# A change to a kernel

A Trainium2 kernel in raw Bass. Each change is traced through the code before it is run; then its result is given, and at the end why.

## The inputs

From the reference program:

~~~python
D_MODEL = 1024
BATCH = 1
SEQ = 256
DEPTH = 1
N_META = 16
CHUNK = 128
PAD_FRONT = CHUNK - N_META
D_MIX = D_MODEL
RET_HEADS = 4
RET_DK = D_MIX // 2 // RET_HEADS
RET_DV = D_MIX // 2 // RET_HEADS
MLSTM_HEADS = 4
MLSTM_DH = D_MIX // 2 // MLSTM_HEADS
CONV_K = 5
N_EXPERTS = 16
EC_CAPACITY = 2
D_FF = 128 * ((8 * D_MODEL // 3 + 127) // 128)
ROPE_BASE = 10000.0
EPS = 1e-6
NEG = -1e30
RET_QK = RET_HEADS * RET_DK
RET_V = RET_HEADS * RET_DV
ML_W = MLSTM_HEADS * MLSTM_DH
N_GATES = 4 * MLSTM_HEADS
PROJ_SIZES = (RET_QK, RET_QK, RET_V, RET_V, ML_W, ML_W, ML_W, ML_W, N_GATES)
PROJ_COLS = sum(PROJ_SIZES)
SPLIT_AT = tuple(int(s) for s in np.cumsum(PROJ_SIZES)[:-1])
DEPTH_2 = 2
N_EVEN = (DEPTH_2 + 1) // 2
N_ODD = DEPTH_2 // 2
NEG_INF = -1e30
Q_BLOCK = 128
FOX_WIDTH = D_MODEL // 2
FOX_HEAD_DIM = 64
FOX_HEADS = FOX_WIDTH // FOX_HEAD_DIM
SC_WIDTH = D_MODEL - FOX_WIDTH
SC_GROUPS = SC_WIDTH // 64
SC_K = 3
LRU_WIDTH = D_MODEL
LRU_BW = 256
RG_CONV_K = 4
def setup_inputs(seed=0):
    out = dict(first_inputs(seed))
    for name, value in second_inputs(seed + 1).items():
        if name != "x":
            out[name + "_2"] = value
    return out
def setup_inputs(seed=0):
    import zlib
    import numpy as np
    out = dict(_drawn_inputs(seed))
    spreads = {}
    factors = {'conv_b': 4.062,
     'g_mix_post_2': 2.719,
     'g_cross_pre_2': 3.533,
     'g_cross_post_2': 3.046,
     'g_ffn_pre_2': 2.792,
     'g_ffn_post_2': 4.259,
     'c_conv_b_2': 4.679,
     'c_b_a_2': 60.135,
     'c_b_i_2': 23.503}
    for name, (base, spread) in spreads.items():
        noise = np.random.default_rng([zlib.crc32(name.encode()), seed]).standard_normal(out[name].shape)
        drawn = base * np.exp(spread * noise) if base else spread * noise
        out[name] = jnp.asarray(drawn.astype(out[name].dtype))
    for name, factor in factors.items():
        out[name] = (out[name] * factor).astype(out[name].dtype)
    return out
~~~

## The kernel

This version passes the check below. Parts that the changes do not touch are left out, as marked.

~~~python
from contextlib import ExitStack
import numpy as np
import concourse.bass as bass
from concourse import mybir
P = 128
F32 = mybir.dt.float32
U32 = mybir.dt.uint32
ALU = mybir.AluOpType
ACT = mybir.ActivationFunctionType
AX = mybir.AxisListType
D = 1024
KT = D // P
SEQ = 256
META = 16
T = META + SEQ
TT = (T + P - 1) // P
ROWS = [min(P, T - P * i) for i in range(TT)]
H = 4
EXP = 16
# ... lines 20 to 31 left out
HF = FT // 2
HP = 46
HCHUNKS = [(p, min(P, p + HP)) for p in range(0, P, HP)]
MPAD = 64
# ... lines 36 to 42 left out
VEC_AT = {}
# ... lines 44 to 49 left out
def constants():
# ... lines 51 to 59 left out
    half = 64
# ... lines 61 to 88 left out
def build(nc, t, out, upto=99):
    with ExitStack() as ctx:
# ... lines 91 to 93 left out
        def S(name):
            if name not in sems:
                sems[name] = ctx.enter_context(nc.semaphore(name))
            return sems[name]
        bank = [ctx.enter_context(nc.psum_tensor(f"bank{i}", [P, 512], F32)) for i in range(8)]
        W = sb("weight_ring", SLOTS * SLOT)
        ident = sb("ident", P)
        ones = sb("ones", P)
        hT = sb("hT", KT * T)
        SQ = sb("squares", KT * T)
        RSTD = sb("rstd", T)
# ... lines 105 to 109 left out
        def vec(name, i):
            tile, at, n = VEC_AT[name]
            return VC[:, tile * P + at + i:tile * P + at + i + 1]
        cursor = [0]
        def z(cols, at=None):
            if at is None:
                at = cursor[0]
# ... lines 117 to 119 left out
        def tiles(ap, n):
            return ap.rearrange("p (t n) -> p t n", t=n)
# ... lines 122 to 178 left out
        xT = z(2048, 8192)
        hN = z(2048, 10240)
        yT = z(2048, 12288)
        work = [14336]
        def cz(cols):
            at = work[0]
# ... lines 185 to 195 left out
        lgate, lu, ta, ti = cz(2048), cz(2048), cz(2048), cz(2048)
# ... lines 197 to 199 left out
        xq, xo = cz(2048), cz(2048)
# ... lines 201 to 209 left out
        for L in range(2):
# ... lines 211 to 235 left out
        pj = Projections()
        A_FIRST = [pj.add(k % 2, "act") for k in range(32)]
        A_OUT = [pj.add(k % 2, "dve") for k in range(8)]
        if True:
            C = {}
# ... lines 241 to 263 left out
        for name, c in C_CHUNKS:
            L = int(name[-1]) if name[-1].isdigit() else None
            if name == "ab":
                entry = C["ab", c]
            elif name in ("ab_out", "c_out"):
                entry = C["mix_out", 0 if name == "ab_out" else 1, c]
            elif name == "c_in":
                entry = C["c_in", (c + 4) % 8]
            elif name in ("c_a", "c_i"):
                entry = C["c_gates", 3 if name == "c_a" else 7]
# ... lines 274 to 276 left out
            elif name[:-1] == "down":
                entry = C["down", L, 3]
            else:
                entry = C[name[:-1], L, c]
# ... lines 281 to 287 left out
        def taken_after(who, k):
            return sum(1 for e in pj.entries[:k + 1] if e[1] == who)
# ... lines 290 to 293 left out
        def proj_ready(eng, k):
            eng.wait_ge(S("proj_ready"), k + 1)
# ... lines 296 to 300 left out
        def _(sp):
            x, meta = t["x"][0], t["meta_tokens"]
            xt = tiles(xtok, TT)
            sp.dma_start(xt[0:META, 0, :], meta).then_inc(S("x_landed"), 16)
            sp.dma_start(xt[META:P, 0, :], x[0:P - META, :]).then_inc(S("x_landed"), 16)
            sp.dma_start(xt[:, 1, :], x[P - META:2 * P - META, :]).then_inc(S("x_landed"), 16)
            sp.dma_start(xt[0:META, 2, :], x[2 * P - META:SEQ, :]).then_inc(S("x_landed"), 16)
# ... lines 308 to 310 left out
            for k, (name, c) in enumerate(A_CHUNKS):
                if k >= SLOTS:
                    sp.wait_ge(S("proj_ready"), 2 * (k - SLOTS + 1))
# ... lines 314 to 352 left out
            for s in range(ESLOTS):
                sp.wait_ge(S("proj_ready"), 2 * last_a_use(s))
                gate_load(0, s)
            sp.wait_ge(S("proj_ready"), 2 * NA)
# ... lines 357 to 368 left out
            def chunk_source(name, c):
                col = slice(256 * c, 256 * c + 256)
                if name == "ab":
                    at = 256 * c if c < 6 else 8 + 256 * c
# ... lines 373 to 388 left out
            for k, (name, c) in enumerate(C_CHUNKS):
                s = k % SLOTS
                if k < SLOTS:
                    g = min(g for g in range(ESLOTS) if DOWN_END[g] * D >= (s + 1) * SLOT)
                    sp.wait_ge(S("down_used"), 8 * EXP - 8 + max(g, min(s, ESLOTS - 1)) + 1)
# ... lines 394 to 403 left out
        def _(pool):
            pool.memset(ones[:], 1.0).then_inc(S("ones_ready"), 1)
            for tile, group in enumerate(VEC_ROWS):
                for name, n in group:
                    at = VEC_AT[name][1]
# ... lines 409 to 411 left out
                    pool.dma_start(vrow[at:at + n, tile * P:(tile + 1) * P],
# ... lines 413 to 434 left out
            pool.wait_ge(S("proj_ready"), 2 * NA)
            pool.dma_start(own[0:EXP], t["own"]).then_inc(S("own_landed"), 16)
# ... lines 437 to 442 left out
            pool.wait_ge(S("norm_out"), 8 * 4)
            pool.tensor_copy(mwork, mm_l[:, 0, :]).then_inc(S("mwork_ready"), 1)
            with pool.Fori(1, EXP) as e:
# ... lines 446 to 449 left out
            pool.wait_ge(S("xs_ready"), EXP)
            pool.tensor_copy(ste3, st3[:, :, EXP * CAP:(EXP + 1) * CAP]).then_inc(S("ste_ready"), 1)
            if upto < 3:
                return
            pool.wait_ge(S("norm_out"), 8 * 6)
            pool.dma_start(fox_bar, t["bar_causal"]).then_inc(S("fox_tables"), 16)
            pool.dma_start(fpick[0:8], t["pick"]).then_inc(S("fox_tables"), 16)
# ... lines 457 to 475 stand in the diff
                    last.then_inc(S("proj_ready"), 1)
                return last
# ... lines 478 to 482 left out
            for i in range(KT):
                if i >= 4:
                    pe.wait_ge(S("xt_taken_act" if i % 2 == 0 else "xt_taken_dve"), i // 2 - 1)
# ... lines 486 to 490 left out
            for j, n in enumerate(VEC_COUNT):
# ... lines 492 to 494 left out
            norm_sum(T)
            u3 = tiles(uT, KT)
            gw = tiles(GW[:], KT)
            pe.wait_ge(S("norm_out"), 8)
# ... lines 499 to 504 left out
            for b in (0, 1):
                pe.wait_ge(S("xt_taken_act"), 4)
                pe.wait_ge(S("xt_taken_dve"), 4)
            def project_a(first, last_chunk):
                for k in range(first, last_chunk):
                    chunk_a(k)
                    column_tile(A_FIRST[2 * k], k % SLOTS, 0, u3, T)
                    column_tile(A_FIRST[2 * k + 1], k % SLOTS, P, u3, T)
# ... lines 513 to 520 left out
            pe.wait_ge(S("proj_taken_act"), 12)
# ... lines 522 to 525 left out
            pe.wait_ge(S("proj_taken_act"), 24)
# ... lines 527 to 541 left out
            def scores(q, k, gate, sem):
                pe.wait_ge(*gate)
# ... lines 544 to 606 left out
            def head_norm(src, n):
                s3 = tiles(src, H)
                sq = tiles(SQ[:, 0:H * T], H)
# ... lines 610 to 629 left out
            pe.wait_ge(S("norm_out"), 16)
# ... lines 631 to 638 left out
            pe.wait_ge(S("proj_taken_dve"), KT)
            for n in range(2 * TT):
                j, half = n // 2, n % 2
# ... lines 642 to 665 left out
            pe.transpose(bank[4][:, EXP:2 * EXP], val2[0:EXP], ident[0:EXP, 0:EXP]).then_inc(S("choice_ready"), 1)
# ... lines 667 to 687 left out
            def scatter(e, i):
# ... lines 689 to 692 left out
                else:
                    pe.wait_ge(S("scatter_taken"), 8 * e + i)
                r, c = MPAD * (i // 4), P * (i % 4)
                pe.matmul(bank[7][:, 0:T], ys[r:r + MPAD, c:c + P], Se[r:r + MPAD, :], start=True, stop=True)\
                    .then_inc(S("scatter_ready"), 1)
# ... lines 698 to 702 left out
            with pe.Fori(0, EXP) as e:
# ... lines 704 to 706 left out
                pe.wait_ge(S("scatter_taken"), 8 * e + 8)
# ... lines 708 to 725 left out
                for j in range(FT):
# ... lines 727 to 731 left out
                    at = P * (j % HF) + MPAD * (j // HF)
                    for half in range(2):
                        last = pe.matmul(bank[6][MPAD * half:MPAD * half + MPAD, :], hidT[:, at:at + MPAD],
                                         W[:, j * D + 512 * half:j * D + 512 * half + 512],
                                         start=(j == 0), stop=(j == FT - 1), skip_group_check=True)
                    if j + 1 in DOWN_END:
                        last.then_inc(S("down_used"), 1)
            for i in range(KT):
# ... lines 740 to 757 stand in the diff
                    pe.wait_ge(S("pt_taken"), n)
                for qi in range(2):
                    for m in range(2):
                        last = pe.transpose(bank[7][:, 256 * m + P * qi:256 * m + P * qi + P],
                                            src[:, 256 * qi + P * m:256 * qi + P * m + P], ident[:])
# ... lines 763 to 771 stand in the diff
                        last = pe.matmul(bank[6][0:8, 0:256], fw[:, i, :], hn3[:, i, :], start=(i == 0), stop=(i == KT - 1))
                    last.then_inc(S("fox_logits"), 1)
                    for k in range(4):
                        pair(("ab", k), C["ab", k], hn3)
                    for k in (4, 5):
# ... lines 777 to 779 left out
                        for m in range(2):
                            for i in range(KT):
                                last = pe.matmul(bank[k % 4][:, 256 * m:256 * m + 256], hn3[:, i, P * m:P * m + P], w[:, i, :],
                                                 start=(i == 0), stop=(i == KT - 1))
                        last.then_inc(S("proj_ready"), 1)
# ... lines 785 to 794 left out
                    pe.wait_ge(S("proj_taken_act"), taken_after("act", C["ab", 5]))
# ... lines 796 to 798 left out
                    for n in range(8):
                        if n < 7:
                            fox_scores(n + 1)
                        if n < 6:
                            pair(("ab", 6 + n), C["ab", 6 + n], hn3)
# ... lines 804 to 808 left out
                        for m in range(2):
                            at = 512 * (n // 4) + 256 * m + 64 * (n % 4)
                            last = pe.matmul(bank[4][r:r + 64, 0:256], v3[:, at:at + 64], fox_pt[n % 2][:, 256 * m:256 * m + 256],
                                             start=(m == 0), stop=(m == 1))
                        last.then_inc(S("att_out"), 1)
                    att[0] = 8
# ... lines 815 to 821 stand in the diff
                        w = None
                        if k % 4 == 0:
                            s = chunk_landed(pe, ("c_a" if k < 4 else "c_i", 0))
# ... lines 825 to 827 left out
                        for half in range(2):
                            for i in range(2):
                                last = pe.matmul(bank[k % 4][:, 256 * half:256 * half + 256], w[:, 2 * b + i, P * half:P * half + P],
                                                 lu3[:, 2 * b + i, :], start=(i == 0), stop=(i == 1))
# ... lines 832 to 845 stand in the diff
                    h = n % 4
                    pe.wait_ge(S("att_exps"), 2 * n)
                    for qi in range(2):
# ... lines 849 to 852 left out
                pe.wait_ge(S("proj_taken_act"), taken_after("act", C["xq", L, 3]))
                n0 = 8 + 4 * L
                cross_scores(n0)
                for n in range(n0, n0 + 4):
# ... lines 857 to 865 left out
                    for dv in range(2):
                        for m in range(2):
                            at = 2048 * L + 256 * (2 * h + dv) + P * m
                            last = pe.matmul(bank[6][:, 256 * dv:256 * dv + 256], v2[:, at:at + P],
                                             att_pt[n % 2][:, 256 * m:256 * m + 256], start=(m == 0), stop=(m == 1))
# ... lines 871 to 884 stand in the diff
                for b in range(4):
                    pe_bank_free(pe, C["down", L, b])
                for c in range(FT // 2):
                    s = chunk_landed(pe, (f"down{L}", c))
                    pe.wait_ge(S("proj_taken_dve"), taken_after("dve", C["up", L, c]))
                    w = tiles(W[:, s * SLOT:(s + 1) * SLOT], 2)
                    for jj in range(2):
                        j = 2 * c + jj
                        for i in range(KT):
                            last = pe.matmul(bank[i // 2][:, 256 * (i % 2):256 * (i % 2) + 256], w[:, jj, P * i:P * i + P],
                                             fh3[:, j, :], start=(j == 0 and i % 2 == 0), stop=(j == FT - 1),
                                             skip_group_check=True)
                            if j == FT - 1 and i % 2 == 1:
                                last.then_inc(S("proj_ready"), 1)
# ... lines 899 to 905 stand in the diff
                for i in range(4):
                    last = pe.transpose(bank[n][:, P * i:P * i + P], x3[:, 4 * half + i, P * j:P * j + P], ident[:])
                last.then_inc(S("out_ready"), 1)
        @block.scalar
        def _(act):
            steps = [0]
            def after(ins):
                steps[0] += 1
# ... lines 914 to 922 stand in the diff
                act.wait_ge(S("norm_sum"), n + 1)
                if n:
                    act.wait_ge(S("norm_out"), [0, 8, 16, 32][n] if n < 4 else 8 * (n + 1))
                after(act.activation(RSTD[:, 0:width], bank[7][:, 0:width], ACT.Ln, bias=eps, scale=1.0 / D))
                act.activation(RSTD[:, 0:width], RSTD[:, 0:width], ACT.Exp, scale=-0.5).then_inc(S("norm_rstd"), 1)
# ... lines 928 to 944 stand in the diff
            act.activation(rowt[0:8], rowt[0:8], ACT.Ln, bias=1.0).then_inc(S("gate_ln"), 1)
            act.wait_ge(S("lam_abs"), 1)
            after(act.activation(lamt[:, 0:8], lamt[:, 0:8], ACT.Exp, scale=-1.0))
            act.activation(lamt[:, 0:8], lamt[:, 0:8], ACT.Ln, bias=1.0).then_inc(S("lam_ln"), 1)
# ... lines 949 to 951 left out
            sq8 = tiles(SQ[:], 8)
            def decay(n):
                h, i = n // TT, n % TT
                at = 256 - P * i
# ... lines 956 to 960 left out
                act.activation(dec[:, h, i, :], dist_fwd[:, at:at + T], ACT.Exp, scale=lg[:, h:h + 1])\
                   .then_inc(S("decay_exps"), 1)
                act.activation(moT[:, (n % 2) * T:(n % 2 + 1) * T], dist_bwd[:, at:at + T], ACT.Exp,
                               scale=lg[:, 4 + h:5 + h]).then_inc(S("decay_exps"), 1)
            def take(k, dst, func=ACT.Copy, scale=1.0, src=None):
                proj_ready(act, k)
                b = bank[pj.entries[k][0]]
                act.activation(dst, b[:, 0:T] if src is None else src(b), func, scale=scale)\
                   .then_inc(S("proj_taken_act"), 1)
            def values(dst, first, count):
                d3 = tiles(dst, TT)
                for j in range(TT):
                    act.wait_ge(S("values_ready"), count + j + 1)
                    act.activation(d3[0:ROWS[j], j, :], bank[4 + j][0:ROWS[j], :], ACT.Copy).then_inc(S("values_taken"), 1)
            act.wait_ge(S("pads_ready"), 2)
            mv_T, mo_T, rq_T, rk_T, rv_T, rg_T = (tiles(x, H) for x in (mvT, moT, rqT, rkT, rvT, rgT))
            for k in range(12):
                if k < 8:
                    take(k, qkp[:, k, PAD:PAD + T])
                else:
                    take(k, mv_T[:, k - 8, :])
                decay(k)
                if 2 <= k < 10:
                    act.wait_ge(S("conv_ready"), k - 1)
                    act.activation(sq8[:, k - 2, :], qk[:, k - 2, :], ACT.Tanh, scale=0.5).then_inc(S("conv_tanh"), 1)
            act.wait_ge(S("xt_ready"), KT)
            values(mv, 4, 0)
            for k in range(12, 24):
                dst = (rq_T, rk_T, rv_T)[(k - 12) // 4][:, k % 4, :]
                take(k, dst, scale=float(P) ** -0.5 if k < 16 else 1.0)
            values(rv, 4, TT)
            act.wait_ge(S("stab_ready"), 1)
            act.activation(Mr[0:8], Mr[0:8], ACT.Exp, scale=-1.0).then_inc(S("floor_ready"), 1)
            act.wait_ge(S("decay_ready"), H * TT)
            num3 = tiles(NUM, 8)
            def unit_exps(n):
                h, d = n // 2, n % 2
                pt = tiles(SQ[:, (n % 2) * 816:(n % 2 + 1) * 816], TT)
                act.wait_ge(S("args_ready"), n + 1)
                for j in range(TT):
                    lo, hi = (P * j, T) if d == 0 else (0, min(T, P * (j + 1)))
                    last = act.activation(pt[0:ROWS[j], j, lo:hi], pt[0:ROWS[j], j, lo:hi], ACT.Exp, scale=-1.0)
                last.then_inc(S("unit_exps"), 1)
            unit_exps(0)
            for n in range(8):
# ... lines 1006 to 1009 left out
                act.activation(num3[:, 4 * d + h, :], bank[2][:, 0:T], ACT.Copy).then_inc(S("num_taken"), 1)
                if d == 1:
                    for k in (24 + 2 * h, 25 + 2 * h):
                        if k < 28:
                            take(k, mo_T[:, k - 24, :], ACT.Tanh, 0.5)
                        else:
# ... lines 1016 to 1021 stand in the diff
                act.activation(ret3[:, h, :], bank[7][:, 0:T], ACT.Copy).then_inc(S("ret_taken"), 1)
            def head_norm(src, n):
                act.wait_ge(S("hn_centred"), n + 1)
                act.activation(SQ[:, 0:H * T], src, ACT.Square).then_inc(S("hn_squares"), 1)
# ... lines 1026 to 1029 left out
                for h in range(H):
                    last = act.activation(ln[:, h, :], bank[4 + h][:, 0:T], ACT.Ln, bias=eps, scale=1.0 / P)
                after(last)
                act.activation(QK[:, H * T:2 * H * T], QK[:, H * T:2 * H * T], ACT.Exp, scale=-0.5).then_inc(S("hn_rstd"), 1)
            head_norm(RET, 0)
# ... lines 1035 to 1042 stand in the diff
            for j in range(TT):
                last = act.activation(a3[0:ROWS[j], j, :], bank[4][0:ROWS[j], 16 * j:16 * j + 16], ACT.Exp,
                                      bias=smax[0:ROWS[j], j:j + 1], accum_out=ssum[0:ROWS[j], j:j + 1])
                last.then_inc(S("router_exps"), 1)
            ut3 = tiles(utok, TT)
            for n in range(2 * TT):
                j, half = n // 2, n % 2
                act.wait_ge(S("utok_ready"), n + 1)
                act.activation(ut3[0:ROWS[j], j, 512 * half:512 * half + 512], bank[[0, 1, 2, 3, 5, 6][n]][0:ROWS[j], :], ACT.Copy)\
                   .then_inc(S("utok_taken"), 1)
            for b in range(4):
                act.wait_ge(S("mem_ready"), b + 1)
                act.activation(mT[:, 512 * b:512 * b + 512], bank[b][:], ACT.Copy).then_inc(S("mem_taken"), 1)
            act.wait_ge(S("mem_taken"), 4)
            act.wait_ge(S("norm_out"), 16)
            squares(tiles(mT, KT), 256)
            rstd(256)
            act.wait_ge(S("norm_sum"), 3)
            act.memzero(ys).then_inc(S("y_taken"), 1)
            act.memzero(small[0:8, 176:177]).then_inc(S("kv_taken"), 1)
            def take_xs(count):
                act.wait_ge(S("xs_ready"), count)
                act.activation(tiles(xs, KT)[:, :, 0:CAP], tiles(bank[6][:, 0:KT * CAP], KT), ACT.Copy).then_inc(S("xs_taken"), 1)
            take_xs(1)
            with act.Fori(0, EXP) as e:
                act.wait_ge(S("gate_used"), 8 * e + 8)
                for c, (lo, hi) in enumerate(HCHUNKS):
                    act.activation(th[:, HF * lo:HF * hi], bank[c][:, 0:HF * (hi - lo)], ACT.Tanh, scale=0.5)\
                       .then_inc(S("gate_tanh"), 1)
                act.wait_ge(S("kv_used"), e + 1)
                act.activation(kT2[:, bass.ds(256 * e, 256)], bank[7][:, 0:256], ACT.Copy).then_inc(S("kv_half"), 1)
                act.activation(v2[:, bass.ds(256 * e, 256)], bank[7][:, 256:512], ACT.Copy).then_inc(S("kv_taken"), 1)
                take_xs(e + 2)
                for b in range(3):
                    act.wait_ge(S("hidT_ready"), 3 * e + b + 1)
                    n = min(4, HF - 4 * b) * P
                    act.activation(hidT[:, 512 * b:512 * b + n], bank[b][:, 0:n], ACT.Copy).then_inc(S("hidT_taken"), 1)
                act.wait_ge(S("down_used"), 8 * e + 8)
                act.activation(ys, bank[6][:], ACT.Copy).then_inc(S("y_taken"), 1)
# ... lines 1082 to 1106 stand in the diff
                    src = (bank[5] if from_bank else buf)[:, 256 * qi:256 * qi + 256]
                    last = act.activation(buf[:, 256 * qi:256 * qi + 256], src, ACT.Exp,
                                          bias=smax[:, 2 * (n % 2) + qi:2 * (n % 2) + qi + 1], scale=scale,
                                          accum_out=ssum[:, 2 * (n % 2) + qi:2 * (n % 2) + qi + 1])
                    last.then_inc(S("att_exps"), 1)
            def take_probs(n, dst):
                act.wait_ge(S("pt_ready"), n + 1)
                act.activation(dst, bank[7][:], ACT.Copy).then_inc(S("pt_taken"), 1)
            for L in range(2):
                pre_norm()
                if L == 0:
                    act.wait_ge(S("fox_abs"), 1)
                    after(act.activation(frow2[0:8], frow2[0:8], ACT.Exp, scale=-1.0))
                    act.activation(frow2[0:8], frow2[0:8], ACT.Ln, bias=1.0).then_inc(S("fox_ln"), 1)
                    for k in range(6):
                        dst = (fq, fk, fv)[k // 2]
                        take(C["ab", k], dst[:, 512 * (k % 2):512 * (k % 2) + 512], src=lambda b: b[:])
                    att_softmax(0, fox_e[0], 1.0, False)
                    for n in range(8):
                        if n < 6:
                            dst = (fb, fc, fu)[n // 2]
                            take(C["ab", 6 + n], dst[:, 512 * (n % 2):512 * (n % 2) + 512], src=lambda b: b[:])
# ... lines 1129 to 1131 left out
                        if n % 2 == 1:
                            act.wait_ge(S("att_out"), n + 1)
                            ins = act.activation(y3[:, n // 2, :], bank[4][:, 0:256], ACT.Copy)
                            ins.then_inc(S("att_out_taken"), 1)
                    act.wait_ge(S("att_out_taken"), 4)
                else:
                    lup3 = tiles(lup, KT)
                    act.wait_ge(S("lru_pads"), 1)
                    for k in range(4):
                        take(C["c_in", k], lup3[:, 2 * k:2 * k + 2, 3:259], src=lambda b: b[:].rearrange("p (a n) -> p a n", a=2))
                    for k in range(4):
                        take(C["c_in", 4 + k], lgate[:, 512 * k:512 * k + 512], src=lambda b: b[:])
                    act.wait_ge(S("half_bias"), 1)
                    for k in range(8):
                        dst, hb = (ta, half_a) if k < 4 else (ti, half_i)
                        b = k % 4
                        proj_ready(act, C["c_gates", k])
                        src = bank[pj.entries[C["c_gates", k]][0]]
                        act.activation(dst[:, 512 * b:512 * b + 256], src[:, 0:256], ACT.Tanh, bias=hb[:, 2 * b:2 * b + 1], scale=0.5)
                        act.activation(dst[:, 512 * b + 256:512 * b + 512], src[:, 256:512], ACT.Tanh,
                                       bias=hb[:, 2 * b + 1:2 * b + 2], scale=0.5).then_inc(S("proj_taken_act"), 1)
                    act.wait_ge(S("lru_rate"), 1)
                    act.wait_ge(S("proj_taken_act"), taken_after("act", C["c_gates", 7]))
                    for i in range(KT):
                        act.activation(tiles(ta, KT)[:, i, :], tiles(ta, KT)[:, i, :], ACT.Tanh, bias=n2sp[:, i:i + 1],
                                       scale=n2sp[:, i:i + 1]).then_inc(S("lru_tanh"), 1)
                    act.activation(SQ[:, 0:2048], lgate, ACT.Square).then_inc(S("gelu_square"), 1)
# ... lines 1159 to 1165 stand in the diff
                    take(C["xq", L, k], xq[:, 512 * k:512 * k + 512], src=lambda b: b[:])
                n0 = 8 + 4 * L
                att_softmax(n0, att_e[0], 1.0 / 16, True)
                for n in range(n0, n0 + 4):
# ... lines 1170 to 1173 left out
                    act.activation(xo[:, 512 * (n % 4):512 * (n % 4) + 512], bank[6][:], ACT.Copy).then_inc(S("att_out_taken"), 1)
                post_norm([C["xo", L, k] for k in range(4)])
                pre_norm()
                for k in range(FT // 2):
                    n = L * (FT // 2) + k
                    proj_ready(act, C["gate", L, k])
                    if k >= 2:
# ... lines 1181 to 1186 stand in the diff
                act.wait_ge(S("out_ready"), n + 1)
                act.activation(tiles(yT, 2)[:, j, 512 * half:512 * half + 512], bank[n][:], ACT.Copy).then_inc(S("out_rows"), 1)
        @block.vector
        def _(dve):
            steps = [0]
            def after(ins):
                steps[0] += 1
# ... lines 1194 to 1206 stand in the diff
            def wait_rstd():
                norms[0] += 1
                dve.wait_ge(S("norm_rstd"), norms[0])
            ht3, u3 = tiles(hT[:], KT), tiles(uT, KT)
            dve.memset(eps, EPS).then_inc(S("eps_ready"), 1)
# ... lines 1212 to 1217 left out
            for i in range(1, KT, 2):
                dve.wait_ge(S("xt_ready"), i + 1)
                dve.tensor_copy(ht3[:, i, :], bank[i % 4][:, 0:T]).then_inc(S("xt_taken_dve"), 1)
            dve.wait_ge(S("vec_ready"), 1)
            for j, n in enumerate(VEC_COUNT):
# ... lines 1223 to 1232 left out
            norm_apply(ht3, "mix_norm_g", 0, u3, T)
# ... lines 1234 to 1259 left out
            for i in range(8):
                dve.wait_ge(S("proj_taken_act"), i + 1)
# ... lines 1262 to 1338 left out
            dve.wait_ge(S("proj_taken_act"), 28)
# ... lines 1340 to 1369 left out
            for i in range(KT):
                k = A_OUT[i]
                proj_ready(dve, k)
                dve.tensor_tensor(ht3[:, i, :], ht3[:, i, :], bank[pj.entries[k][0]][:, 0:T], ALU.add)\
                   .then_inc(S("proj_taken_dve"), 1)
# ... lines 1375 to 1405 left out
            own3, sp3 = tiles(own, EXP), tiles(spread, EXP)
            dve.tensor_tensor(sp3[0:EXP], own3[0:EXP], idx2[0:EXP, 0:CAP].rearrange("p (a c) -> p a c", a=1).to_broadcast([EXP, EXP, CAP]),
# ... lines 1408 to 1410 left out
            for L in range(2):
                norm_apply(m3, "g_mem_2", 8 * L, tiles(mm[:, 2048 * L:2048 * L + 2048], KT), 256)
            dve.wait_ge(S("choice_ready"), 1)
            dve.tensor_copy(idxT, bank[4][:, 0:EXP])
            after(dve.tensor_copy(gT, bank[4][:, EXP:2 * EXP]))
            st3 = ST.rearrange("p (j s) -> p j s", j=TT)
            dve.memset(st3[:, :, EXP * CAP:], 0.0)
# ... lines 1418 to 1421 left out
            dve.wait_ge(S("norm_sum"), 3)
            dve.wait_ge(S("iota_landed"), 16)
            dve.memset(Se, 0.0).then_inc(S("se_ready"), 1)
            def scatter_add(e):
                for i in range(KT):
                    dve.wait_ge(S("scatter_ready"), 8 * e + i + 1)
                    dve.tensor_tensor(ht3[:, i, :], ht3[:, i, :], bank[7][:, 0:T], ALU.add)\
                       .then_inc(S("scatter_taken"), 1)
            with dve.Fori(0, EXP) as e:
                for c, (lo, hi) in enumerate(HCHUNKS):
# ... lines 1432 to 1440 left out
                for c, (lo, hi) in enumerate(HCHUNKS):
# ... lines 1442 to 1444 left out
            scatter_add(EXP)
            if upto < 3:
                return
            x3, hn3, y3 = tiles(xT, KT), tiles(hN, KT), tiles(yT, KT)
            wait_rstd()
            norm_apply(ht3[:, :, META:T], "final_norm_g", 0, x3, 256)
# ... lines 1451 to 1460 stand in the diff
                after(dve.reciprocal(ssum[:, s], ssum[:, s]))
                for qi in range(2):
# ... lines 1463 to 1465 left out
            for L in range(2):
                pre_norm("g_mix_pre_2", L)
                if L == 0:
# ... lines 1469 to 1491 left out
                    for n in range(8):
# ... lines 1493 to 1495 left out
                        if n == 7:
                            cu3, fu3, fb3 = tiles(cu, 4), tiles(fu, 4), tiles(fb, 4)
                            dve.memset(cu3[:, :, 0:2], 0.0)
                            dve.wait_ge(S("proj_taken_act"), taken_after("act", C["ab", 11]))
                            after(dve.tensor_tensor(cu3[:, :, 2:258], tiles(fc, 4), fu3, ALU.mult))
                            for i in range(4):
                                ins = dve.tensor_scalar(fu3[:, i, :], cu3[:, i, 0:256], vec("ab_conv_w_2", i), None, ALU.mult)
                            after(ins)
                            for tap in (1, 2):
                                for i in range(4):
                                    ins = dve.scalar_tensor_tensor(out=fu3[:, i, :], in0=cu3[:, i, tap:tap + 256],
                                                                   scalar=vec("ab_conv_w_2", 4 * tap + i), in1=fu3[:, i, :],
# ... lines 1508 to 1512 left out
                else:
# ... lines 1514 to 1516 left out
                    for k in range(4):
                        dve.wait_ge(S("proj_taken_act"), taken_after("act", C["c_in", k]))
# ... lines 1519 to 1529 left out
                    dve.wait_ge(S("proj_taken_act"), taken_after("act", C["c_gates", 7]))
# ... lines 1531 to 1535 left out
                    dve.tensor_scalar(ta, ta, -1e-30, None, ALU.min).then_inc(S("lru_denom"), 1)
                    dve.wait_ge(S("gelu_square"), 1)
                    after(dve.tensor_scalar(SQ[:, 0:2048], SQ[:, 0:2048], 0.044715, 1.0, ALU.mult, ALU.add))
                    dve.tensor_tensor(SQ[:, 0:2048], SQ[:, 0:2048], lgate, ALU.mult).then_inc(S("gelu_cubic"), 1)
                    dve.wait_ge(S("gelu_tanh"), 1)
                    after(dve.scalar_tensor_tensor(out=SQ[:, 0:2048], in0=SQ[:, 0:2048], scalar=1.0, in1=lgate, op0=ALU.add, op1=ALU.mult))
                    dve.wait_ge(S("lru_sqrt"), 1)
# ... lines 1543 to 1563 left out
                for k in range(FT // 2):
# ... lines 1565 to 1567 left out
                    dve.scalar_tensor_tensor(out=fth[k % 2], in0=fth[k % 2], scalar=1.0, in1=bank[pj.entries[kg][0]][:],
                                             op0=ALU.add, op1=ALU.mult).then_inc(S("proj_taken_dve"), 1)
                    dve.wait_ge(S("proj_taken_dve"), taken_after("dve", kg))
                    proj_ready(dve, ku)
                    dve.scalar_tensor_tensor(out=fhid[:, 512 * k:512 * k + 512], in0=fth[k % 2], scalar=0.5,
                                             in1=bank[pj.entries[ku][0]][:], op0=ALU.mult, op1=ALU.mult)\
                       .then_inc(S("proj_taken_dve"), 1)
# ... lines 1575 to 1594 left out
~~~

## The check

Each version is built for the chip and then run in the instruction-level simulator with its race detector on. The run must end, and the outputs must be finite and agree with the reference within bounds. A version can fail by a data race, a semaphore race, a deadlock, NaN or inf, wrong values, a read of memory that it has not written, or a refusal by the build. The simulator fills memory that was never written with NaN and refuses most reads of bytes that still belong to an earlier tile.

## Change 1, to the kernel above

~~~diff
--- before.py
+++ after.py
@@ -457,19 +457,24 @@
         @block.tensor
         def _(pe):
             norms = [0]
-            def norm_sum(width, where=7):
-                n = norms[0]
-                norms[0] += 1
-                pe.wait_ge(S("norm_squares"), n + 1)
+            def norm_part(q, width):
+                pe.wait_ge(S("norm_squares"), 4 * norms[0] + q + 1)
                 sq = tiles(SQ[:, 0:KT * width], KT)
-                for i in range(KT):
-                    last = pe.matmul(bank[where][:, 0:width], ones[:], sq[:, i, :], start=(i == 0), stop=(i == KT - 1))
-                last.then_inc(S("norm_sum"), 1)
-            def column_tile(k, slot, off, moving, width, at=0, kt=KT, wait=True, done=True):
+                for i in (2 * q, 2 * q + 1):
+                    last = pe.matmul(bank[7][:, 0:width], ones[:], sq[:, i, :], start=(i == 0), stop=(i == KT - 1))
+                if q == 3:
+                    last.then_inc(S("norm_sum"), 1)
+                    norms[0] += 1
+            def norm_sum(width):
+                for q in range(4):
+                    norm_part(q, width)
+            def column_tile(k, slot, off, moving, width, at=0, kt=KT, wait=True, done=True, fresh=None):
                 if wait:
                     pe_bank_free(pe, k)
                 w = tiles(W[:, slot * SLOT:(slot + 1) * SLOT], kt)
                 for i in range(kt):
+                    if fresh is not None:
+                        pe.wait_ge(S("norm_out"), fresh + i + 1)
                     last = pe.matmul(bank[pj.entries[k][0]][:, at:at + width], w[:, i, off:off + P], moving[:, i, :],
                                      start=(i == 0), stop=(i == kt - 1))
                 if done:
@@ -740,18 +745,30 @@
                 scatter(EXP, i)
             if upto < 3:
                 return
+            pe.wait_ge(S("scatter_taken"), 8 * (EXP + 1))
             norm_sum(256)
             hn3 = tiles(hN, KT)
             outs = [8 * 5]
-            def norm_done(n=8):
-                outs[0] += n
+            def norm_done():
+                outs[0] += 8
                 pe.wait_ge(S("norm_out"), outs[0])
-            def pair(key, entry, moving, width=256, kt=KT):
+            def pair(key, entry, moving, fresh=False):
                 s = chunk_landed(pe, key)
                 pe_bank_free(pe, entry)
                 for half in range(2):
-                    last = column_tile(entry, s, P * half, moving, width, at=256 * half, wait=False, done=False)
+                    last = column_tile(entry, s, P * half, moving, 256, at=256 * half, wait=False, done=False,
+                                       fresh=outs[0] - 8 if fresh and half == 0 else None)
                 last.then_inc(S("proj_ready"), 1)
+            def pre_normed():
+                norm_sum(256)
+                outs[0] += 8
+            def post_normed(pairs):
+                for k, one in enumerate(pairs):
+                    one()
+                    if k:
+                        norm_part(k - 1, 256)
+                norm_part(3, 256)
+                outs[0] += 8
             def transpose_probs(n, e2, src, pairs):
                 pe.wait_ge(S("att_probs"), n + 1)
                 if n:
@@ -763,9 +780,9 @@
                 last.then_inc(S("pt_ready"), 1)
             att = [0]
             for L in range(2):
-                norm_sum(256)
-                norm_done()
+                pre_normed()
                 if L == 0:
+                    pe.wait_ge(S("norm_out"), outs[0])
                     pe.wait_ge(S("fox_w_landed"), 16)
                     fw = tiles(GW[:, 0:64], KT)
                     for i in range(KT):
@@ -815,7 +832,7 @@
                     pe.wait_ge(S("mixed"), 2)
                 else:
                     for k in range(8):
-                        pair(("c_in", (k + 4) % 8), C["c_in", k], hn3)
+                        pair(("c_in", (k + 4) % 8), C["c_in", k], hn3, k == 0)
                     lu3 = tiles(lu, KT)
                     pe.wait_ge(S("lru_conv"), KT)
                     for k in range(8):
@@ -832,14 +849,11 @@
                         last.then_inc(S("proj_ready"), 1)
                     pe.wait_ge(S("mixed"), 3)
                 y3 = tiles(yT, KT)
+                post_normed([lambda k=k: pair(("ab_out" if L == 0 else "c_out", k), C["mix_out", L, k], y3)
+                             for k in range(4)])
+                pre_normed()
                 for k in range(4):
-                    pair(("ab_out" if L == 0 else "c_out", k), C["mix_out", L, k], y3)
-                norm_sum(256)
-                norm_done()
-                norm_sum(256)
-                norm_done()
-                for k in range(4):
-                    pair((f"xq{L}", k), C["xq", L, k], hn3)
+                    pair((f"xq{L}", k), C["xq", L, k], hn3, k == 0)
                 xq3 = tiles(xq, KT)
                 kk = kT2[:, 2048 * L:2048 * L + 2048]
                 def cross_scores(n):
@@ -871,14 +885,10 @@
                     last.then_inc(S("att_out"), 1)
                 pe.wait_ge(S("att_out_taken"), 4 + 4 * L + 4)
                 xo3 = tiles(xo, KT)
-                for k in range(4):
-                    pair((f"xo{L}", k), C["xo", L, k], xo3)
-                norm_sum(256)
-                norm_done()
-                norm_sum(256)
-                norm_done()
+                post_normed([lambda k=k: pair((f"xo{L}", k), C["xo", L, k], xo3) for k in range(4)])
+                pre_normed()
                 for k in range(FT // 2):
-                    pair((f"gate{L}", k), C["gate", L, k], hn3)
+                    pair((f"gate{L}", k), C["gate", L, k], hn3, k == 0)
                     pair((f"up{L}", k), C["up", L, k], hn3)
                 fh3 = tiles(fhid, FT)
                 pe_bank_free(pe, C["down", L, 0])
@@ -899,7 +909,8 @@
                     if c < FT // 2 - 1:
                         last.then_inc(S("ffn_down_used"), 1)
                 norm_sum(256)
-                norm_done()
+                outs[0] += 8
+            pe.wait_ge(S("norm_out"), outs[0])
             x3 = tiles(xT, KT)
             for n in range(4):
                 j, half = n // 2, n % 2
@@ -914,9 +925,16 @@
                 ins.then_inc(S("act_step"), 1)
                 act.wait_ge(S("act_step"), steps[0])
             norms = [0]
-            def squares(src3, width):
-                n = norms[0]
-                act.activation(tiles(SQ[:, 0:KT * width], KT), src3, ACT.Square).then_inc(S("norm_squares"), 1)
+            def log_exp_set():
+                act.preload_act_table_set("natural_log_exp_and_others")
+            def squares_pair(q, src, width):
+                act.activation(tiles(SQ[:, 0:KT * width], KT)[:, 2 * q:2 * q + 2, :], src, ACT.Square)\
+                   .then_inc(S("norm_squares"), 1)
+            def squares(src3, width, ready=None):
+                for q in range(4):
+                    if ready:
+                        act.wait_ge(S(ready[0]), ready[1] + 2 * q + 2)
+                    squares_pair(q, src3[:, 2 * q:2 * q + 2, :], width)
             def rstd(width):
                 n = norms[0]
                 norms[0] += 1
@@ -928,17 +946,18 @@
             act.dma_start(ident[:], t["ident"]).then_inc(S("ident_landed"), 16)
             act.dma_start(lgt[:, 8:16], t["ret_decay_logit"].rearrange("a d h -> a (d h)").to_broadcast([P, 8]))\
                .then_inc(S("logit_landed"), 16)
+            log_exp_set()
             act.wait_ge(S("logit_abs"), 1)
             after(act.activation(lgt[:, 0:8], lgt[:, 0:8], ACT.Exp, scale=-1.0))
             act.activation(lgt[:, 0:8], lgt[:, 0:8], ACT.Ln, bias=1.0).then_inc(S("logit_ln"), 1)
             ht3, u3 = tiles(hT[:], KT), tiles(uT, KT)
+            act.wait_ge(S("eps_ready"), 1)
             for i in range(0, KT, 2):
                 act.wait_ge(S("xt_ready"), i + 1)
                 act.activation(ht3[:, i, :], bank[i % 4][:, 0:T], ACT.Copy).then_inc(S("xt_taken_act"), 1)
-            act.wait_ge(S("xt_taken_act"), 4)
-            act.wait_ge(S("xt_taken_dve"), 4)
-            act.wait_ge(S("eps_ready"), 1)
-            squares(ht3, T)
+                act.wait_ge(S("xt_taken_act"), i // 2 + 1)
+                act.wait_ge(S("xt_taken_dve"), i // 2 + 1)
+                squares_pair(i // 2, ht3[:, i:i + 2, :], T)
             rstd(T)
             act.wait_ge(S("gate_abs"), 1)
             after(act.activation(rowt[0:8], rowt[0:8], ACT.Exp, scale=-1.0))
@@ -1016,6 +1035,7 @@
                             take(k, rg_T[:, k - 28, :])
             act.wait_ge(S("proj_taken_act"), 32)
             act.activation(QK[:, 0:H * T], rgT, ACT.Tanh, scale=0.5).then_inc(S("rg_tanh"), 1)
+            log_exp_set()
             ret3 = tiles(RET, H)
             for h in range(H):
                 act.wait_ge(S("ret_ready"), h + 1)
@@ -1035,8 +1055,7 @@
             head_norm(HM, 1)
             if upto < 2:
                 return
-            act.wait_ge(S("proj_taken_dve"), KT)
-            squares(ht3, T)
+            squares(ht3, T, ("proj_taken_dve", 0))
             rstd(T)
             a3 = tiles(aff, TT)
             act.wait_ge(S("router_max"), 2)
@@ -1082,25 +1101,23 @@
             if upto < 3:
                 return
             x3, hn3, y3 = tiles(xT, KT), tiles(hN, KT), tiles(yT, KT)
-            act.wait_ge(S("scatter_taken"), 8 * (EXP + 1))
-            squares(ht3[:, :, META:T], 256)
+            log_exp_set()
+            act.wait_ge(S("scatter_ready"), 8 * (EXP + 1))
+            squares(ht3[:, :, META:T], 256, ("scatter_taken", 8 * EXP))
             rstd(256)
             outs = [8 * 5]
-            def normed(n=8):
-                outs[0] += n
-                act.wait_ge(S("norm_out"), outs[0])
             def pre_norm():
-                act.wait_ge(S("norm_out"), outs[0])
-                squares(x3, 256)
+                squares(x3, 256, ("norm_out", outs[0] - 8))
                 rstd(256)
-                normed()
+                outs[0] += 8
             def post_norm(entries):
                 for n, k in enumerate(entries):
-                    take(k, hN[:, 512 * n:512 * n + 512], src=lambda b: b[:])
-                act.wait_ge(S("proj_taken_act"), taken_after("act", entries[-1]))
-                squares(hn3, 256)
+                    proj_ready(act, k)
+                    b = bank[pj.entries[k][0]]
+                    squares_pair(n, tiles(b[:], 2), 256)
+                    act.activation(hN[:, 512 * n:512 * n + 512], b[:], ACT.Copy).then_inc(S("proj_taken_act"), 1)
                 rstd(256)
-                normed()
+                outs[0] += 8
             def att_softmax(n, buf, scale, from_bank):
                 act.wait_ge(S("att_max"), n + 1)
                 for qi in range(2):
@@ -1159,7 +1176,9 @@
                     act.wait_ge(S("gelu_cubic"), 1)
                     act.activation(SQ[:, 0:2048], SQ[:, 0:2048], ACT.Tanh, scale=float(np.sqrt(2 / np.pi))).then_inc(S("gelu_tanh"), 1)
                     act.wait_ge(S("lru_denom"), 1)
-                    act.activation(ta, ta, ACT.Sqrt, scale=-1.0).then_inc(S("lru_sqrt"), 1)
+                    log_exp_set()
+                    after(act.activation(ta, ta, ACT.Ln, scale=-1.0))
+                    act.activation(ta, ta, ACT.Exp, scale=0.5).then_inc(S("lru_sqrt"), 1)
                 post_norm([C["mix_out", L, k] for k in range(4)])
                 pre_norm()
                 for k in range(4):
@@ -1181,6 +1200,7 @@
                         act.wait_ge(S("proj_taken_dve"), taken_after("dve", C["up", L, k - 2]))
                     act.activation(fth[k % 2], bank[pj.entries[C["gate", L, k]][0]][:], ACT.Tanh, scale=0.5)\
                        .then_inc(S("ffn_tanh"), 1)
+                log_exp_set()
                 post_norm([C["down", L, k] for k in range(4)])
             for n in range(4):
                 j, half = n // 2, n % 2
@@ -1194,13 +1214,12 @@
                 ins.then_inc(S("dve_step"), 1)
                 dve.wait_ge(S("dve_step"), steps[0])
             norms = [0]
-            def norm_apply(src3, gain, layer_at, dst3, width, post=False):
+            def norm_apply(src3, gain, layer_at, dst3, width):
                 n = norms[0]
                 for i in range(KT):
                     last = dve.scalar_tensor_tensor(out=dst3[:, i, :], in0=src3[:, i, :], scalar=vec(gain, layer_at + i),
                                                     in1=RSTD[:, 0:width], op0=ALU.mult, op1=ALU.mult)
-                    if not post:
-                        last.then_inc(S("norm_out"), 1)
+                    last.then_inc(S("norm_out"), 1)
                 return last
             def magnitude(dst, src):
                 return dve.scalar_tensor_tensor(out=dst, in0=src, scalar=-1.0, in1=src, op0=ALU.mult, op1=ALU.max)
@@ -1451,10 +1470,17 @@
             def pre_norm(gain, L):
                 wait_rstd()
                 norm_apply(x3, gain, 8 * L, hn3, 256)
+            scaled = [0]
             def post_norm(gain, L):
                 wait_rstd()
-                after(norm_apply(hn3, gain, 8 * L, hn3, 256, post=True))
-                dve.tensor_tensor(xT, xT, hN, ALU.add).then_inc(S("norm_out"), 8)
+                for i in range(KT + 1):
+                    if i < KT:
+                        scaled[0] += 1
+                        dve.scalar_tensor_tensor(out=hn3[:, i, :], in0=hn3[:, i, :], scalar=vec(gain, 8 * L + i),
+                                                 in1=RSTD[:, 0:256], op0=ALU.mult, op1=ALU.mult).then_inc(S("post_scaled"), 1)
+                    if i:
+                        dve.wait_ge(S("post_scaled"), scaled[0] - (i < KT))
+                        dve.tensor_tensor(x3[:, i - 1, :], x3[:, i - 1, :], hn3[:, i - 1, :], ALU.add).then_inc(S("norm_out"), 1)
             def att_normalise(n, buf):
                 s = slice(2 * (n % 2), 2 * (n % 2) + 2)
                 dve.wait_ge(S("att_exps"), 2 * n + 2)
~~~

### Trace

1. Hunks in order.
 - PE: `norm_part` replaces `norm_sum`'s body (bank 7, SQ, `norm_squares` now four per norm); `column_tile` gains `fresh`.
 - PE: a `scatter_taken` wait before the final norm; `pair`, `pre_normed`, `post_normed`.
 - PE, both layers: most `norm_done` waits dropped or replaced by `fresh` on the first pair; output norms interleaved with pairs.
 - PE: one `norm_out` wait before the last transposes.
 - ACT: `log_exp_set` preloads, `squares_pair`, `squares(..., ready)`; the first norm is squared by pairs; the second waits on `proj_taken_dve`, the final one on `scatter_ready`/`scatter_taken`.
 - ACT: `pre_norm` and `post_norm` lose their closing waits; post squares come straight from PSUM; Sqrt becomes Ln and Exp.
 - DVE: `norm_apply` always increments; `post_norm` runs per tile with `post_scaled`.

2. Count of `norm_squares`. ACT adds four per norm. PE waits for `4 * norms[0] + q + 1`, and `norms[0]` rises only at q = 3. Norm 0 waits 1 to 4, norm 4 waits 17 to 20. Visible norms: mix, ffn, memory, final, then six per layer. The memory norm's PE call is in left-out lines; the visible `squares(tiles(mT, KT), 256)` supplies four. ACT reads bank 7 for every norm, so the dropped `where` argument has no visible user.

3. First norm. At i = 0 ACT copies tile 0, waits `xt_taken_act` 1 and `xt_taken_dve` 1, and squares tiles 0 and 1. DVE copies tile 1 first, so 1 means tile 1. At i = 6 the waits are 4 and 4. Can ACT block DVE here? DVE's tile copies wait on `xt_ready`, and PE's waits from tile 4 on need only earlier copies. `eps_ready` comes from a memset issued before those copies. No cycle.

4. Second norm. `("proj_taken_dve", 0)` waits 2, 4, 6, 8, and DVE's tile i increments to i + 1, so tiles 2q and 2q+1 are final. SQ was last used by the head norms, whose sums ACT has read in its own Ln calls. The moving operand of the output projection is in left-out lines; nothing printed places it in SQ.

5. Final norm: does PE overwrite bank 7 while DVE still reads scatter results? Part 0's squares can be done at `scatter_taken` 130, while tile 7 is read until 136. The new `pe.wait_ge(S("scatter_taken"), 8 * (EXP + 1))` waits for 136 before the first matmul. ACT's waits are 130, 132, 134, 136 on base 128. The loop gives 16 × 8 and `scatter_add(EXP)` eight more, so these match tile by tile. `scatter_ready` 136 also makes every PE read of `ys` and `Se` finish before SQ is written.

6. Count of `norm_out`. Before the final norm it is 32 (mix 8, ffn 8, memory twice 8), after it 40. ACT's first `pre_norm` has outs 40 and waits 34, 36, 38, 40. The norm then gives 48, so outs = 48. After the post norm outs = 56, and the next `pre_norm` waits 50 to 56. DVE adds one per finished tile of `x3`, so 50 means tiles 0 and 1. `rstd` waits 8·(n+1): n = 4 gives 40, n = 5 gives 48, n = 6 gives 56, each the end of the previous norm, so RSTD is free. PE ends at 40 + 12·8 = 136, which DVE also reaches. The Pool wait of 48 keeps its meaning.

7. `fresh`. After `pre_normed` outs is base + 8, so `outs[0] - 8` is base and tile i waits base + i + 1, exactly when DVE finishes `hn3[:, i]`. Half 0 covers all eight tiles, so half 1 and later pairs need no wait. L = 0 waits for the full count before `fw`, so its unmarked pairs are covered.

8. `post_normed` order: pair 0, pair 1, part 0, pair 2, part 1, pair 3, part 2, part 3. The printed multi-matmul entries use banks `k % 4` and the norm uses bank 7, so open groups do not share a bank. Part 0 waits for ACT's square of pair 0, which needs only `proj_ready` of pair 0. No cycle. Is bank 7 free? The pre norm's Ln is under `after`, so its read ends before ACT's next squares release PE. The probability copy out of bank 7 is an earlier ACT instruction than those squares.

9. ACT `post_norm`. `tiles(b[:], 2)` is [128, 2, 256], matching SQ tiles 2n and 2n+1 and hN columns 512n. `proj_taken_act` is on the Copy, after the square; ACT is strict FIFO, so the bank is released after both reads. The wait on the last copy is gone: can DVE read hN too early? The copy precedes Ln and the Exp that increments `norm_rstd`. The Trainium skill's PSUM page states that ScalarE's queue is strict FIFO and that engine-attached updates fire on completion. `unit_exps` already relies on one increment for three activations. DVE waits `norm_rstd`, so it reads finished copies. Nothing on ACT reads hN back any more.

10. DVE `post_norm`. i = 0 scales tile 0. At i = 1 tile 1 is scaled, scaled = 2, the wait is for 1, and tile 0 is added. At i = 4 the wait is for 4 and tile 3 is added. At i = 8 nothing is scaled, the wait is for 8, and tile 7 is added. The second call continues at 9. The same-engine read after write that the Trainium skill's VectorE page calls unsafe without a semaphore is therefore guarded. The next pre norm's read of `x3` is ordered through ACT's squares and `norm_rstd`.

11. Removed ACT waits: `fth`, `lup` and `xq` could be rewritten while DVE or PE uses old contents. Each such write follows `proj_ready` of a pair that PE started only after all eight `norm_out` increments, so earlier DVE work is ordered. SQ reuse by `ACT.Square` of `lgate` follows the `norm_sum` wait.

12. Square root. `ta` is at most -1e-30, so Ln sees at least 1e-30: about -69, and exp of half is 1e-15, as Sqrt gave. `after` orders Ln before Exp. Table error is a few hundred ULP at worst by the ScalarE page's exp figures; accuracy of Ln at such tiny inputs is not stated, but those results are near zero. The preload names a set the Trainium skill lists as having exp and ln; whether the builder accepts the call is not visible.

13. The riskiest new access is norm part 0 into bank 7 during the last scatter, closed by the 136 wait; next is the pairwise squaring of `x3`, closed by `norm_out` counts. No fault was followed to the end, and residual doubt lies in left-out lines. The forecast is a pass.

Verdict before the run: it passes the check (chance of passing: 86 in 100).

### Result

The version passed the check.

## Why change 1 passed

A near version failed with a data race:

~~~text
PsumBankConflict: PSUM bank conflict (core 0): PE WRITE(bank7) and the earlier DVE READ(bank7) both use PSUM bank 7, partitions 0-31, and nothing orders them: the earlier instruction is DVE instruction #529 and engine PE is only synchronized with DVE instructions through #528.
Prior Instruction I-5695 : DVE TensorTensor wait:S[scatter_ready]>=136 out=[dt.float32@hT_set+1904:[[2176, 128], [1, 272]]] in=[dt.float32@hT_set+1904:[[2176, 128], [1, 272]], dt.float32@bank7_set:[[512, 128], [1, 272]]] op=AluOpType.add  update:S[scatter_taken]++1
[cut]
~~~

From that version to this one:

~~~diff
--- before.py
+++ after.py
@@ -746,4 +746,5 @@
             if upto < 3:
                 return
+            pe.wait_ge(S("scatter_taken"), 8 * (EXP + 1))
             norm_sum(256)
             hn3 = tiles(hN, KT)
~~~

The weak point is bank 7 at the end of the last scatter. ACT used to wait for `scatter_taken` at 8 × 17 = 136 before any squaring. Now `squares(ht3[:, :, META:T], 256, ("scatter_taken", 8 * EXP))` asks only for 130 before the first pair (in effect 135, since ACT's wait for `scatter_ready` 136 comes first and PE's eighth scatter matmul follows its own wait for 135), and `norm_part(0, 256)` needs only that first `norm_squares` increment before it writes bank 7. Tile 7 may still be unread there. `pe.wait_ge(S("scatter_taken"), 8 * (EXP + 1))` holds PE until all 136 reads are taken.

The near version lacks only that line. Its message names DVE #529, waiting for `scatter_ready` 136 and adding at hT+1904, which is 7 × 272, tile 7. PE is synchronised only through #528. That is likely its own scatter wait, `8 * e + i` = 128 + 7 = 135, which covers the add of tile 6. The message gives no id for the PE write; it is likely the first matmul of part 0. The rule is in the message: two engines on one bank and partitions need an order. The PSUM page says the same for the chip, where the pair, if it overlapped in time, would raise `PSUM_COLLISION` (not run).

Other loosened waits close by count, among them `norm_out` 34 to 40 for the first `pre_norm`, and `post_scaled` inside each post norm.

The trace in hindsight. The forecast was right. Step 5 decided it: it found part 0 possible at 130 against a read lasting to 136, and closed it with the added wait; the near version's message shows that pair. Its "can be done at `scatter_taken` 130" is too early: ACT first waits for `scatter_ready` 136, and the matmul that gives it follows PE's wait for 135, so only the add of tile 7 is left open. The conclusion holds.

Step 11 is false in "a pair that PE started only after all eight `norm_out` increments". With `fresh`, the pair starts at base + 1, as step 7 says. Its `proj_ready` still follows base + 8, because half 0 waits for all eight, so the conclusion holds.

The pass settles that the builder accepts `preload_act_table_set` and that the Ln and Exp form stays within the bounds in the simulator. Step 4 (operand of the output projection), step 2 (PE's memory norm) and step 8 (bank assignment) rested partly on left-out lines.

To carry over. When one engine's wait for the whole of a loop is split into per-tile waits, check which other engine was ordered through it, above all one that next writes the PSUM bank the last trip still reads.
